# A change to a kernel

A Trainium2 kernel in Tile. Each change is traced through the code before it is run; then its result is given, and at the end why.

## The reference

~~~python
import math
import jax, jax.numpy as jnp
from jax import lax
import numpy as np
D_MODEL = 1024
BATCH = 1
SEQ = 512
DEPTH = 1
N_MEM = 256
D_FF = 2816
D_CONV = D_MODEL
CONV_WIDTH = 31
D_SGU = D_MODEL
SGU_GROUPS = 4
CHUNK = 128
X_HEADS = 4
X_HEAD_DIM = D_MODEL // X_HEADS
D_IN = 2 * D_CONV + 2 * D_SGU + 2 * D_MODEL
EPS_RMS = 1e-6
EPS_LN = 1e-5
kernel_name = "hybrid_conformer_gmlp_memxattn_block"
def rms_norm(x, g):
    xf = x.astype(jnp.float32)
    y = xf * lax.rsqrt(jnp.mean(xf * xf, axis=-1, keepdims=True) + EPS_RMS)
    return (y * g.astype(jnp.float32)).astype(x.dtype)
def layer_norm(x, g, b):
    xf = x.astype(jnp.float32)
    mu = jnp.mean(xf, axis=-1, keepdims=True)
    xc = xf - mu
    var = jnp.mean(xc * xc, axis=-1, keepdims=True)
    y = xc * lax.rsqrt(var + EPS_LN)
    return (y * g.astype(jnp.float32) + b.astype(jnp.float32)).astype(x.dtype)
def swiglu(x, w_gu, w_down):
    gu = x @ w_gu
    g, u = jnp.split(gu, 2, axis=-1)
    return (jax.nn.silu(g) * u) @ w_down
def causal_depthwise_conv(a, w, b):
    c = a.shape[-1]
    y = lax.conv_general_dilated(
        a, w.astype(a.dtype)[:, None, :],
        window_strides=(1,), padding=[(CONV_WIDTH - 1, 0)],
        dimension_numbers=("NWC", "WIO", "NWC"),
        feature_group_count=c)
    return y + b.astype(a.dtype)
def conformer_conv_branch(a_val, a_gate, conv_w, conv_b, ln_g, ln_b, w_a_out):
    a = a_val * jax.nn.sigmoid(a_gate)
    a = causal_depthwise_conv(a, conv_w, conv_b)
    a = jax.nn.silu(layer_norm(a, ln_g, ln_b))
    return a @ w_a_out
def spatial_gating_branch(u, v, ln_g, ln_b, sgu_w, sgu_b, w_b_out):
    bsz, s, _ = u.shape
    u = jax.nn.gelu(u)
    v = layer_norm(jax.nn.gelu(v), ln_g, ln_b)
    n_chunks = s // CHUNK
    gd = D_SGU // SGU_GROUPS
    vc = v.reshape(bsz, n_chunks, CHUNK, SGU_GROUPS, gd)
    mask = jnp.tril(jnp.ones((CHUNK, CHUNK), dtype=bool))
    w_s = jnp.where(mask[None], sgu_w, 0.0).astype(v.dtype)
    mixed = jnp.einsum("gts,bcsgd->bctgd", w_s, vc)
    mixed = mixed + jnp.transpose(sgu_b)[None, None, :, :, None].astype(v.dtype)
    out = u * mixed.reshape(bsz, s, D_SGU)
    return out @ w_b_out
def memory_cross_attention(xn, memn, w_q, w_kv, w_o):
    bsz, s, _ = xn.shape
    q = (xn @ w_q).reshape(bsz, s, X_HEADS, X_HEAD_DIM)
    kv = memn @ w_kv
    k, v = jnp.split(kv, 2, axis=-1)
    k = k.reshape(bsz, N_MEM, X_HEADS, X_HEAD_DIM)
    v = v.reshape(bsz, N_MEM, X_HEADS, X_HEAD_DIM)
    scores = jnp.einsum("bshd,bmhd->bhsm", q.astype(jnp.float32), k.astype(jnp.float32))
    p = jax.nn.softmax(scores * (1.0 / math.sqrt(X_HEAD_DIM)), axis=-1).astype(v.dtype)
    o = jnp.einsum("bhsm,bmhd->bshd", p, v).reshape(bsz, s, D_MODEL)
    return o @ w_o
def setup_inputs(seed: int = 0) -> dict:
    key = jax.random.key(seed)
    ks = jax.random.split(key, 32)
    def dense(k, shape, fan_in):
        return jax.random.normal(k, shape, jnp.float32) * (fan_in ** -0.5)
    def gain(k, shape):
        return 1.0 + 0.02 * jax.random.normal(k, shape, jnp.float32)
    def small(k, shape):
        return 0.02 * jax.random.normal(k, shape, jnp.float32)
    L = DEPTH
    return {
        "x": jax.random.normal(ks[0], (BATCH, SEQ, D_MODEL), jnp.float32),
        "mem": jax.random.normal(ks[1], (BATCH, N_MEM, D_MODEL), jnp.float32),
        "ffn1_norm": gain(ks[2], (L, D_MODEL)),
        "ffn1_w_gu": dense(ks[3], (L, D_MODEL, 2 * D_FF), D_MODEL),
        "ffn1_w_down": dense(ks[4], (L, D_FF, D_MODEL), D_FF),
        "mix_norm": gain(ks[5], (L, D_MODEL)),
        "w_in": dense(ks[6], (L, D_MODEL, D_IN), D_MODEL),
        "b_in": small(ks[7], (L, D_IN)),
        "conv_w": dense(ks[8], (L, CONV_WIDTH, D_CONV), CONV_WIDTH),
        "conv_b": small(ks[9], (L, D_CONV)),
        "conv_ln_g": gain(ks[10], (L, D_CONV)),
        "conv_ln_b": small(ks[11], (L, D_CONV)),
        "w_a_out": dense(ks[12], (L, D_CONV, D_MODEL), D_CONV),
        "sgu_ln_g": gain(ks[13], (L, D_SGU)),
        "sgu_ln_b": small(ks[14], (L, D_SGU)),
        "sgu_w": dense(ks[15], (L, SGU_GROUPS, CHUNK, CHUNK), CHUNK),
        "sgu_b": gain(ks[16], (L, SGU_GROUPS, CHUNK)),
        "w_b_out": dense(ks[17], (L, D_SGU, D_MODEL), D_SGU),
        "w_out": dense(ks[18], (L, D_MODEL, D_MODEL), D_MODEL),
        "xattn_norm": gain(ks[19], (L, D_MODEL)),
        "mem_norm": gain(ks[20], (L, D_MODEL)),
        "w_q": dense(ks[21], (L, D_MODEL, D_MODEL), D_MODEL),
        "w_kv": dense(ks[22], (L, D_MODEL, 2 * D_MODEL), D_MODEL),
        "w_o": dense(ks[23], (L, D_MODEL, D_MODEL), D_MODEL),
        "ffn2_norm": gain(ks[24], (L, D_MODEL)),
        "ffn2_w_gu": dense(ks[25], (L, D_MODEL, 2 * D_FF), D_MODEL),
        "ffn2_w_down": dense(ks[26], (L, D_FF, D_MODEL), D_FF),
        "final_norm": gain(ks[27], (D_MODEL,)),
    }
def reference(x, mem, ffn1_norm, ffn1_w_gu, ffn1_w_down, mix_norm, w_in, b_in,
              conv_w, conv_b, conv_ln_g, conv_ln_b, w_a_out,
              sgu_ln_g, sgu_ln_b, sgu_w, sgu_b, w_b_out, w_out,
              xattn_norm, mem_norm, w_q, w_kv, w_o,
              ffn2_norm, ffn2_w_gu, ffn2_w_down, final_norm):
    split_at = [D_CONV, 2 * D_CONV, 2 * D_CONV + D_SGU, 2 * D_CONV + 2 * D_SGU,
                2 * D_CONV + 2 * D_SGU + D_MODEL]
    h = x
    for l in range(DEPTH):
        h = h + 0.5 * swiglu(rms_norm(h, ffn1_norm[l]), ffn1_w_gu[l], ffn1_w_down[l])
        n = rms_norm(h, mix_norm[l])
        p = n @ w_in[l] + b_in[l]
        a_val, a_gate, b_u, b_v, g_a, g_b = jnp.split(p, split_at, axis=-1)
        y_a = conformer_conv_branch(a_val, a_gate, conv_w[l], conv_b[l],
                                    conv_ln_g[l], conv_ln_b[l], w_a_out[l])
        y_b = spatial_gating_branch(b_u, b_v, sgu_ln_g[l], sgu_ln_b[l],
                                    sgu_w[l], sgu_b[l], w_b_out[l])
        merged = jax.nn.sigmoid(g_a) * y_a + jax.nn.sigmoid(g_b) * y_b
        h = h + merged @ w_out[l]
        h = h + memory_cross_attention(rms_norm(h, xattn_norm[l]), rms_norm(mem, mem_norm[l]),
                                       w_q[l], w_kv[l], w_o[l])
        h = h + 0.5 * swiglu(rms_norm(h, ffn2_norm[l]), ffn2_w_gu[l], ffn2_w_down[l])
    return rms_norm(h, final_norm)
_drawn_inputs = setup_inputs
def setup_inputs(seed=0):
    import zlib
    import numpy as np
    out = dict(_drawn_inputs(seed))
    spreads = {}
    factors = {'ffn1_norm': 6.219,
     'mix_norm': 4.545,
     'b_in': 4.824,
     'conv_b': 16.87,
     'conv_ln_g': 49.438,
     'conv_ln_b': 47.773,
     'sgu_ln_g': 21.979,
     'sgu_ln_b': 22.479,
     'sgu_b': 8.0,
     'xattn_norm': 8.0,
     'mem_norm': 8.0,
     'ffn2_norm': 24.282,
     'final_norm': 30.436}
    for name, (base, spread) in spreads.items():
        noise = np.random.default_rng([zlib.crc32(name.encode()), seed]).standard_normal(out[name].shape)
        drawn = base * np.exp(spread * noise) if base else spread * noise
        out[name] = __import__('jax').numpy.asarray(drawn.astype(out[name].dtype))
    for name, factor in factors.items():
        out[name] = (out[name] * factor).astype(out[name].dtype)
    return out
~~~

## The kernel

This version passes the check below.

~~~python
import math
from collections import deque
from contextlib import ExitStack
import concourse.bass as bass
import concourse.tile as tile
from concourse import mybir
from concourse.masks import make_identity
from concourse._compat import with_exitstack
F32 = mybir.dt.float32
F32R = mybir.dt.float32r
AF = mybir.ActivationFunctionType
ALU = mybir.AluOpType
PSUM = bass.MemoryType.PSUM
P = 128
D = 1024
T = 512
NM = 256
DT = D // P
TT = T // P
MT = NM // P
DFF = 2816
FT = DFF // P
CW = 31
GROUPS = 4
GD = D // GROUPS
HEADS = 4
HD = D // HEADS
EPS_RMS = 1e-6
EPS_LN = 1e-5
MM_US, SPLIT_US, OP_US = 0.65, 1.14, 0.66
VECS = [("ffn1_norm", 8), ("mix_norm", 8), ("xattn_norm", 8), ("mem_norm", 8), ("ffn2_norm", 8),
        ("final_norm", 8), ("conv_b", 8), ("conv_ln_g", 8), ("conv_ln_b", 8), ("b_in", 32),
        ("conv_w", 8 * CW), ("sgu_b", GROUPS)]
VOFF, _o = {}, 0
for _n, _w in VECS:
    VOFF[_n] = _o
    _o += _w
NV = _o
@with_exitstack
def conformer_layer(ctx: ExitStack, tc: tile.TileContext, xT, memT, vecs, rows, w_gu1, w_dn1, w_in_f, w_in_t,
                    w_a, w_b, sgu_wT, w_out, w_q, w_k, w_v, w_o, w_gu2, w_dn2, outT):
    nc = tc.nc
    V, S, G, PE = nc.vector, nc.scalar, nc.gpsimd, nc.tensor
    const = ctx.enter_context(tc.tile_pool(name="const", bufs=1))
    wpool = ctx.enter_context(tc.tile_pool(name="wpool", bufs=1))
    tmp = ctx.enter_context(tc.tile_pool(name="tmp", bufs=1))
    big = ctx.enter_context(tc.tile_pool(name="big", bufs=1))
    ps = ctx.enter_context(tc.tile_pool(name="ps", bufs=6, space=PSUM))
    ps2 = ctx.enter_context(tc.tile_pool(name="ps2", bufs=2, space=PSUM))
    vec = const.tile([P, NV], F32, name="vec")
    h = const.tile([P, DT, T], F32, name="h")
    xhi = const.tile([P, DT, T], F32R, name="xhi")
    xlo = const.tile([P, DT, T], F32R, name="xlo")
    xh = [xhi[:, k, :] for k in range(DT)]
    xl = [xlo[:, k, :] for k in range(DT)]
    ident = const.tile([P, P], F32, name="ident")
    ones = const.tile([P, P], F32, name="ones")
    avg = const.tile([P, P], F32, name="avg")
    mhalf = const.tile([P, TT], F32, name="mhalf")
    make_identity(nc, ident)
    G.memset(ones, 1.0)
    G.memset(avg, 1.0 / D)
    G.memset(mhalf, -0.5)
    def col(name, i):
        return vec[:, VOFF[name] + i:VOFF[name] + i + 1]
    def ev(name, n=T, dt=F32):
        return tmp.tile([P, n], dt, tag="ev", name=name, bufs=5)
    def wfetch(srcs, name):
        raw = wpool.tile([P, 1024], F32, tag="raw", name=name, bufs=4)
        n = 0
        for src in srcs:
            m = src.shape[1] * src.shape[2]
            nc.sync.dma_start(out=raw[:, n:n + m], in_=src.rearrange("p k c -> p (k c)"))
            n += m
        return raw[:, :n]
    def wsplit(raw, c, name):
        n = raw.shape[1]
        hi = wpool.tile([P, 1024], F32R, tag="whi", name=name + "h", bufs=3)[:, :n]
        lo = wpool.tile([P, 1024], F32R, tag="wlo", name=name + "l", bufs=3)[:, :n]
        S.copy(out=hi, in_=raw)
        V.tensor_tensor(out=lo, in0=raw, in1=hi.bitcast(F32), op=ALU.subtract)
        return hi.rearrange("p (k c) -> p k c", c=c), lo.rearrange("p (k c) -> p k c", c=c)
    def wload(src, name):
        return wsplit(wfetch([src], name), src.shape[2], name)
    def mm3(out, whi, wlo, ahi, alo, start, stop):
        PE.matmul(out, whi, ahi, start=start, stop=False)
        PE.matmul(out, whi, alo, start=False, stop=False)
        PE.matmul(out, wlo, ahi, start=False, stop=stop)
    steps = deque()
    room = [None]
    def spend(us):
        if room[0] is not None:
            room[0] = min(room[0], 4.0) - us
            while steps and room[0] > 0:
                used = next(steps[0], None)
                if used is None:
                    steps.popleft()
                else:
                    room[0] -= used
    def spend_all():
        while steps:
            for _ in steps.popleft():
                pass
        room[0] = None
    def new_ps(name):
        return ps.tile([P, T], F32, tag="mm", name=name)
    def part(acc, wsrc, ahi, alo, k0, k1, name):
        nk = wsrc.shape[1]
        whi, wlo = wload(wsrc[:, k0:k1, :], f"{name}w{k0}")
        for k in range(k0, k1):
            mm3(acc, whi[:, k - k0, :], wlo[:, k - k0, :], ahi[k], alo[k], k == 0, k == nk - 1)
        spend(SPLIT_US - MM_US * (k1 - k0) * acc.shape[1] / T)
    def linear(wsrc, ahi, alo, name, n=T):
        nk = wsrc.shape[1]
        acc = new_ps(name)[:, :n]
        for k0 in range(0, nk, 8):
            part(acc, wsrc, ahi, alo, k0, min(nk, k0 + 8), name)
        return acc
    def linear_pair(wsrcs, ahi, alo, name):
        accs = [new_ps(f"{name}{i}") for i in range(2)]
        for k0 in range(0, DT, DT // 2):
            ks = slice(k0, k0 + DT // 2)
            whi, wlo = wsplit(wfetch([w[:, ks, :] for w in wsrcs], f"{name}w{k0}"), P, f"{name}w{k0}")
            for k in range(k0, k0 + DT // 2):
                for i in range(2):
                    c = i * DT // 2 + k - k0
                    mm3(accs[i], whi[:, c, :], wlo[:, c, :], ahi[k], alo[k], k == 0, k == DT - 1)
        return accs
    def linear_rows(wsrc, ahi, alo, ntok, name):
        nk = wsrc.shape[1]
        accs = [new_ps(f"{name}{t}") for t in range(ntok)]
        for k0 in range(0, nk, 2):
            whi, wlo = wload(wsrc[:, k0:k0 + 2, :], f"{name}w{k0}")
            for k in (k0, k0 + 1):
                for t in range(ntok):
                    a_h, a_l = ahi[k][:, t * P:(t + 1) * P], alo[k][:, t * P:(t + 1) * P]
                    PE.matmul(accs[t], a_h, whi[:, k - k0, :], start=k == 0, stop=False)
                    PE.matmul(accs[t], a_h, wlo[:, k - k0, :], start=False, stop=False)
                    PE.matmul(accs[t], a_l, whi[:, k - k0, :], start=False, stop=k == nk - 1)
            spend(SPLIT_US - MM_US * 2 * ntok)
        return accs
    def split(hi, lo, src):
        S.copy(out=hi, in_=src)
        V.tensor_tensor(out=lo, in0=src, in1=hi.bitcast(F32), op=ALU.subtract)
    def split_scaled(hi, lo, src, g):
        S.activation(hi, src, AF.Copy, scale=g)
        V.scalar_tensor_tensor(out=lo, in0=src, scalar=g, in1=hi.bitcast(F32), op0=ALU.mult, op1=ALU.subtract)
    def add_square(acc, src, first):
        if first:
            S.activation(acc, src, AF.Square)
        else:
            sq = ev("sq", acc.shape[1])
            S.activation(sq, src, AF.Square)
            V.tensor_tensor(out=acc, in0=acc, in1=sq, op=ALU.add)
    def pow_mhalf(ms, n, name):
        r = tmp.tile([P, TT], F32, tag="rcol", name=name, bufs=3)[:, :n]
        G.tensor_tensor(out=r, in0=ms, in1=mhalf[:, :n], op=ALU.pow)
        return r
    def rstat(accs, n, eps, name, copy=True):
        nt = n // P
        pc = ps2.tile([P, T], F32, tag="st", name=name + "c")[:, :nt]
        for t in range(nt):
            for i, acc in enumerate(accs):
                PE.matmul(pc[:, t:t + 1], acc[:, t * P:(t + 1) * P], avg[:, 0:1], start=i == 0, stop=i == len(accs) - 1)
        ms = tmp.tile([P, TT], F32, tag="ms", name=name + "m", bufs=2)[:, :nt]
        V.tensor_scalar(out=ms, in0=pc, scalar1=eps, scalar2=None, op0=ALU.add)
        rc = pow_mhalf(ms, nt, name + "r")
        dg = ev(name + "d", n)
        for t in range(nt):
            V.tensor_scalar(out=dg[:, t * P:(t + 1) * P], in0=ident, scalar1=rc[:, t:t + 1], scalar2=None, op0=ALU.mult)
        pb = ps2.tile([P, T], F32, tag="st", name=name + "b")[:, :n]
        PE.matmul(pb, ones, dg, start=True, stop=True)
        if not copy:
            return rc, pb
        rb = tmp.tile([P, n], F32, tag=f"rb{n}", name=name + "rb", bufs=1)
        S.copy(out=rb, in_=pb)
        return rc, rb
    def split_x(m, g):
        split_scaled(xhi[:, m, :], xlo[:, m, :], h[:, m, :], col(g, m))
    def prep(m, g, acc):
        split_x(m, g)
        add_square(acc, h[:, m, :], m == 0)
    def new_acc(name):
        return tmp.tile([P, T], F32, tag="acc", name=name, bufs=1)
    def slot(name, dt=F32):
        return big.tile([P, T], dt, tag="s", name=name, bufs=50)
    def pair(name):
        return slot(name + "h", F32R), slot(name + "l", F32R)
    def gate_up(pg, pu, rb, j):
        g1 = ev("g1")
        V.tensor_tensor(out=g1, in0=pg, in1=rb, op=ALU.mult)
        s1 = ev("s1")
        S.activation(s1, g1, AF.Silu)
        u1 = ev("u1")
        V.tensor_tensor(out=u1, in0=pu, in1=rb, op=ALU.mult)
        f = ev("f")
        V.tensor_tensor(out=f, in0=s1, in1=u1, op=ALU.mult)
        hi, lo = pair(f"f{j}")
        split(hi, lo, f)
        return hi, lo
    def ffn_up(w_gu, rb, first=()):
        f = [gate_up(pg, pu, rb, j) for j, (pg, pu) in enumerate(first)]
        for j in range(len(first), FT):
            pg = linear(w_gu[j], xh, xl, f"g{j}")
            pu = linear(w_gu[FT + j], xh, xl, f"u{j}")
            f.append(gate_up(pg, pu, rb, j))
        return [a for a, _ in f], [b for _, b in f]
    def add_half(m, pd, ts=slice(0, T)):
        V.scalar_tensor_tensor(out=h[:, m, ts], in0=pd, scalar=0.5, in1=h[:, m, ts], op0=ALU.mult, op1=ALU.add)
    HF = DT // 2
    raws = []
    for k in range(DT):
        nc.sync.dma_start(out=h[:, k, :], in_=xT[:, k, :])
        if k == 0:
            nc.sync.dma_start(out=vec, in_=vecs)
        if k % 2 == 0:
            j, k0 = k // 2 % 2, k // HF * HF
            raws.append(wfetch([w_gu1[j][:, k0:k0 + HF, :], w_gu1[FT + j][:, k0:k0 + HF, :]], f"first{k}"))
    firsts = [(new_ps(f"fg{j}"), new_ps(f"fu{j}")) for j in range(2)]
    ws = []
    for k in range(DT):
        split_x(k, "ffn1_norm")
        if k % HF < 2:
            ws.append(wsplit(raws[len(ws)], P, f"first{k}"))
        if k % HF == 0:
            continue
        for kk in (k - 1, k) if k % HF == 1 else (k,):
            for j in range(2):
                whi, wlo = ws[kk // HF * 2 + j]
                for i in range(2):
                    c = i * HF + kk % HF
                    mm3(firsts[j][i], whi[:, c, :], wlo[:, c, :], xh[kk], xl[kk], kk == 0, kk == DT - 1)
    acc = new_acc("acc0")
    for k in range(DT):
        add_square(acc, h[:, k, :], k == 0)
    _, rb = rstat([acc], T, EPS_RMS, "n1")
    fh, fl = ffn_up(w_gu1, rb, firsts)
    mh, ml = [], []
    macc = tmp.tile([P, NM], F32, tag="macc", name="macc", bufs=1)
    def mem_operands(k0):
        raw = wfetch([memT[:, k0:k0 + HF, :]], f"mem{k0}")
        for k in range(HF):
            if k % 2 == 0:
                hi, lo = pair(f"m{k0 + k}")
            c = slice(k % 2 * NM, (k % 2 + 1) * NM)
            m = raw[:, k * NM:(k + 1) * NM]
            split_scaled(hi[:, c], lo[:, c], m, col("mem_norm", k0 + k))
            add_square(macc, m, k0 + k == 0)
            mh.append(hi[:, c])
            ml.append(lo[:, c])
    acc = new_acc("acc1")
    for m in range(DT):
        add_half(m, linear(w_dn1[m], fh, fl, f"d{m}"))
        add_square(acc, h[:, m, :], m == 0)
        if m in (2, 4):
            mem_operands((m - 2) // 2 * HF)
    mrc, mrb = rstat([macc], NM, EPS_RMS, "nm")
    kts = []
    def key(m):
        if m % 2 == 0:
            kts.append(slot(f"kt{m}"))
        pk = linear(w_k[m], mh, ml, f"pk{m}", n=NM)
        V.tensor_tensor(out=kts[-1][:, m % 2 * NM:(m % 2 + 1) * NM], in0=pk, in1=mrb, op=ALU.mult)
        spend(OP_US / 2)
    for m in range(6):
        key(m)
        if m == 1:
            _, rb = rstat([acc], T, EPS_RMS, "n2")
            for k in range(DT):
                t = ev("xn")
                V.scalar_tensor_tensor(out=t, in0=h[:, k, :], scalar=col("mix_norm", k), in1=rb, op0=ALU.mult,
                                       op1=ALU.mult)
                split(xh[k], xl[k], t)
    csum = slot("csum")
    aps, cv = [], []
    def conv(i0):
        cs = [slot(f"cv{i0 + n}") for n in range(2)]
        cv.extend(cs)
        for back in range(CW):
            for n in range(2):
                i = i0 + n
                o, w = cs[n][:, back:], col("conv_w", i * CW + CW - 1 - back)
                if back == 0:
                    S.activation(o, aps[i], AF.Identity, scale=w, bias=col("conv_b", i))
                else:
                    V.scalar_tensor_tensor(out=o, in0=aps[i][:, :T - back], scalar=w, in1=o, op0=ALU.mult, op1=ALU.add)
                    yield OP_US
        if i0 == 0:
            V.tensor_tensor(out=csum, in0=cs[0], in1=cs[1], op=ALU.add)
        else:
            for n in range(2):
                V.tensor_tensor(out=csum, in0=csum, in1=cs[n], op=ALU.add)
        yield OP_US
    room[0] = 0
    for i in range(DT):
        pv = linear(w_in_f[i], xh, xl, f"av{i}")
        pg = linear(w_in_f[DT + i], xh, xl, f"ag{i}")
        g1 = ev("ag1")
        S.activation(g1, pg, AF.Sigmoid, bias=col("b_in", 8 + i))
        ap = slot(f"ap{i}")
        V.scalar_tensor_tensor(out=ap, in0=pv, scalar=col("b_in", i), in1=g1, op0=ALU.add, op1=ALU.mult)
        aps.append(ap)
        spend(OP_US)
        if i % 2:
            steps.append(conv(i - 1))
    wsr = slot("wsr")
    nc.gpsimd.dma_start(out=wsr, in_=sgu_wT.rearrange("s g t -> s (g t)"))
    wsr3 = wsr.rearrange("s (g t) -> s g t", g=GROUPS)
    G.affine_select(out=wsr3, in_=wsr3, compare_op=ALU.is_ge, fill=0.0, base=0, pattern=[[0, GROUPS], [1, P]],
                    channel_multiplier=-1)
    wsh, wsl = pair("ws")
    split(wsh, wsl, wsr)
    def row(i, half, name):
        t = slot(name)
        nc.gpsimd.dma_start(out=t, in_=rows[i:i + 1, half * T:(half + 1) * T].partition_broadcast(P))
        return t
    def token_major(which):
        out = [[None, None] for _ in range(TT)]
        for half in range(2):
            br = row(which, half, f"br{which}{half}")
            accs = linear_rows(w_in_t[2 * which + half], xh, xl, TT, f"r{which}{half}")
            for t in range(TT):
                o = slot(f"uv{which}{half}{t}")
                V.tensor_tensor(out=o, in0=accs[t], in1=br, op=ALU.add)
                S.activation(o, o, AF.Gelu_apprx_tanh)
                out[t][half] = o
            spend(TT * OP_US)
        return out
    vb = token_major(1)
    gr = [row(2, i, f"gr{i}") for i in range(2)]
    bb = [row(3, i, f"bb{i}") for i in range(2)]
    def norm_v():
        for t in range(TT):
            st = tmp.tile([P, 2, 6], F32, tag="st6", name="st", bufs=2)
            for half in range(2):
                V.bn_stats(out=st[:, half, :], in_=vb[t][half])
                yield OP_US
            mv = tmp.tile([P, 2], F32, tag="mv", name="mv", bufs=2)
            V.bn_aggr(out=mv, in_=st)
            va = tmp.tile([P, 1], F32, tag="va", name="va", bufs=2)
            V.tensor_scalar(out=va, in0=mv[:, 1:2], scalar1=EPS_LN, scalar2=None, op0=ALU.add)
            rs = pow_mhalf(va, 1, "rs")
            for half in range(2):
                V.scalar_tensor_tensor(out=vb[t][half], in0=vb[t][half], scalar=mv[:, 0:1], in1=gr[half],
                                       op0=ALU.subtract, op1=ALU.mult)
                yield OP_US
            for half in range(2):
                V.scalar_tensor_tensor(out=vb[t][half], in0=vb[t][half], scalar=rs, in1=bb[half], op0=ALU.mult,
                                       op1=ALU.add)
                yield OP_US
    steps.appendleft(norm_v())
    ub = token_major(0)
    def split_v(half, t):
        vh, vl = pair("v")
        split(vh, vl, vb[t][half])
        spend(OP_US)
        return vh, vl
    def mix(half, t, vh, vl):
        pm = new_ps("pm")
        for g2 in range(2):
            gs = slice(g2 * GD, (g2 + 1) * GD)
            ws = slice((2 * half + g2) * P, (2 * half + g2 + 1) * P)
            mm3(pm[:, gs], wsh[:, ws], wsl[:, ws], vh[:, gs], vl[:, gs], True, True)
        for g2 in range(2):
            gs = slice(g2 * GD, (g2 + 1) * GD)
            V.scalar_tensor_tensor(out=ub[t][half][:, gs], in0=pm[:, gs], scalar=col("sgu_b", 2 * half + g2),
                                   in1=ub[t][half][:, gs], op0=ALU.add, op1=ALU.mult)
        spend(OP_US)
    obh, obl = [], []
    def transposed_u(k):
        pt = ps2.tile([P, T], F32, tag="st", name="pt")
        for t in range(TT):
            PE.transpose(pt[:, t * P:(t + 1) * P], ub[t][k // 4][:, (k % 4) * P:(k % 4 + 1) * P], ident)
        hi, lo = pair(f"ob{k}")
        split(hi, lo, pt)
        obh.append(hi)
        obl.append(lo)
        spend(OP_US)
    vts = [[None, None], [None, None]]
    def value(half):
        accs = linear_rows(w_v[half], mh, ml, MT, f"pv{half}")
        for t in range(MT):
            vts[t][half] = slot(f"vt{half}{t}")
            S.activation(vts[t][half], accs[t], AF.Copy, scale=mrc[:, t:t + 1])
    nv = split_v(0, 0)
    rest = [lambda m=m: key(m) for m in range(6, DT)] + [lambda: value(0), lambda: None, lambda: value(1)]
    for m in range(DT):
        if m < len(rest):
            rest[m]()
        v = nv
        if m + 1 < DT:
            nv = split_v((m + 1) // TT, (m + 1) % TT)
        mix(m // TT, m % TT, *v)
        if m >= TT:
            transposed_u(m - TT)
    for k in range(TT, DT):
        transposed_u(k)
    tb = []
    for m in range(DT):
        pg = linear(w_in_f[3 * DT + m], xh, xl, f"gb{m}")
        g1 = ev("gb1")
        S.activation(g1, pg, AF.Sigmoid, bias=col("b_in", 24 + m))
        py = linear(w_b[m], obh, obl, f"yb{m}")
        tb.append(slot(f"tb{m}"))
        V.tensor_tensor(out=tb[m], in0=py, in1=g1, op=ALU.mult)
        spend(OP_US)
    def gate_a(m):
        pg = linear(w_in_f[2 * DT + m], xh, xl, f"ga{m}")
        g1 = slot(f"sga{m}")
        S.activation(g1, pg, AF.Sigmoid, bias=col("b_in", 16 + m))
        return g1
    sga = [gate_a(m) for m in range(2)]
    spend_all()
    pmean = ps2.tile([P, T], F32, tag="st", name="pmean")
    PE.matmul(pmean, avg, csum, start=True, stop=True)
    mean = ev("mean")
    S.copy(out=mean, in_=pmean)
    csq = new_acc("csq")
    for i in range(DT):
        V.tensor_tensor(out=cv[i], in0=cv[i], in1=mean, op=ALU.subtract)
        add_square(csq, cv[i], i == 0)
    _, rln = rstat([csq], T, EPS_LN, "nc")
    sga += [gate_a(m) for m in range(2, DT)]
    aah, aal = [], []
    for i in range(DT):
        V.tensor_tensor(out=cv[i], in0=cv[i], in1=rln, op=ALU.mult)
        y = ev("lny")
        S.activation(y, cv[i], AF.Identity, scale=col("conv_ln_g", i), bias=col("conv_ln_b", i))
        sg = ev("lns")
        S.activation(sg, y, AF.Sigmoid)
        V.tensor_tensor(out=y, in0=y, in1=sg, op=ALU.mult)
        hi, lo = pair(f"aa{i}")
        split(hi, lo, y)
        aah.append(hi)
        aal.append(lo)
    mgh, mgl = [], []
    py01 = linear_pair([w_a[0], w_a[1]], aah, aal, "ya")
    for m in range(DT):
        py = py01[m] if m < 2 else linear(w_a[m], aah, aal, f"ya{m}")
        g1 = ev("ga1")
        V.tensor_tensor(out=g1, in0=py, in1=sga[m], op=ALU.mult)
        V.tensor_tensor(out=g1, in0=g1, in1=tb[m], op=ALU.add)
        hi, lo = pair(f"mg{m}")
        split(hi, lo, g1)
        mgh.append(hi)
        mgl.append(lo)
    for m in range(DT):
        po = linear(w_out[m], mgh, mgl, f"o{m}")
        if m == 0:
            acc = new_acc("acc2")
        V.tensor_tensor(out=h[:, m, :], in0=po, in1=h[:, m, :], op=ALU.add)
        prep(m, "xattn_norm", acc)
    rc, rb = rstat([acc], T, EPS_RMS, "n3")
    acc = new_acc("acc3")
    oh, ol = [], []
    scale = 1.0 / math.sqrt(HD)
    HT = HD // P
    kh, kl = [], []
    for i in range(DT // 2):
        hi, lo = pair(f"k{i}")
        split(hi, lo, kts[i])
        for c in (slice(0, NM), slice(NM, 2 * NM)):
            kh.append(hi[:, c])
            kl.append(lo[:, c])
    vh, vl = [[None, None], [None, None]], [[None, None], [None, None]]
    for half in range(2):
        for t in range(MT):
            vh[t][half], vl[t][half] = pair(f"vm{half}{t}")
            split(vh[t][half], vl[t][half], vts[t][half])
    def query(i):
        pq = linear(w_q[i], xh, xl, f"pq{i}")
        t = ev("qt")
        V.tensor_tensor(out=t, in0=pq, in1=rb, op=ALU.mult)
        hi, lo = pair(f"q{i}")
        split(hi, lo, t)
        return hi, lo
    def softmax(hd):
        out = []
        for t2 in range(0, TT, 2):
            sc = ps2.tile([P, 2, NM], F32, tag="st", name="sc")
            for u in range(2):
                ts = slice((t2 + u) * P, (t2 + u + 1) * P)
                for i in range(HT):
                    k = hd * HT + i
                    mm3(sc[:, u, :], q[k][0][:, ts], q[k][1][:, ts], kh[k], kl[k], i == 0, i == HT - 1)
            mx = tmp.tile([P, 4, 2], F32, tag="mx", name="mx", bufs=4)
            V.reduce_max(out=mx[:, 0, :], in_=sc, axis=mybir.AxisListType.X)
            V.tensor_scalar(out=mx[:, 1, :], in0=mx[:, 0, :], scalar1=-scale, scalar2=None, op0=ALU.mult)
            pr = slot("pr")
            for u in range(2):
                S.activation(pr[:, u * NM:(u + 1) * NM], sc[:, u, :], AF.Exp, scale=scale, bias=mx[:, 1, u:u + 1],
                             accum_out=mx[:, 2, u:u + 1])
            V.reciprocal(out=mx[:, 3, :], in_=mx[:, 2, :])
            for u in range(2):
                e = pr[:, u * NM:(u + 1) * NM]
                V.tensor_scalar(out=e, in0=e, scalar1=mx[:, 3, u:u + 1], scalar2=None, op0=ALU.mult)
                out.append(e)
        return out
    def transposed(pr):
        out = []
        for j in range(MT):
            pt = ps2.tile([P, T], F32, tag="st", name="ptt")
            for t in range(TT):
                PE.transpose(pt[:, t * P:(t + 1) * P], pr[t][:, j * P:(j + 1) * P], ident)
            hi, lo = pair("p")
            split(hi, lo, pt)
            out.append((hi, lo))
        return out
    def weighted(hd, p):
        for i in range(HT):
            k = hd * HT + i
            po = new_ps("po")
            kc = slice(k % 4 * P, (k % 4 + 1) * P)
            for j in range(MT):
                mm3(po, vh[j][k // 4][:, kc], vl[j][k // 4][:, kc], p[j][0], p[j][1], j == 0, j == MT - 1)
            hi, lo = pair(f"oo{k}")
            split(hi, lo, po)
            oh.append(hi)
            ol.append(lo)
    po = [None] * DT
    def attn_out(m, k0, k1):
        if k0 == 0:
            po[m] = new_ps(f"wo{m}")
        part(po[m], w_o[m], oh, ol, k0, k1, f"wo{m}")
        if k1 == DT:
            V.tensor_tensor(out=h[:, m, :], in0=po[m], in1=h[:, m, :], op=ALU.add)
            prep(m, "ffn2_norm", acc)
    q = {}
    def fill(i):
        if i < DT:
            q[i] = query(i)
        elif i == DT:
            attn_out(0, 0, 4)
        else:
            attn_out(i - DT, 0, 6)
    for i in range(3):
        fill(i)
    for hd in range(HEADS):
        pr = softmax(hd)
        fill(2 * hd + 3)
        p = transposed(pr)
        fill(2 * hd + 4)
        weighted(hd, p)
    attn_out(0, 4, 6)
    attn_out(3, 0, 6)
    attn_out(0, 6, 8)
    for m in range(1, 4):
        attn_out(m, 6, 8)
    for m in range(4, DT):
        attn_out(m, 0, 8)
    _, rb = rstat([acc], T, EPS_RMS, "n4")
    fh, fl = ffn_up(w_gu2, rb)
    acc = new_acc("acc4")
    last = DT - 1
    for m in range(last):
        add_half(m, linear(w_dn2[m], fh, fl, f"d{m}"))
        add_square(acc, h[:, m, :], m == 0)
        S.activation(h[:, m, :], h[:, m, :], AF.Copy, scale=col("final_norm", m))
    ws = [wload(w_dn2[last][:, k0:min(FT, k0 + 8), :], f"dl{k0}") for k0 in range(0, FT, 8)]
    for i in range(2):
        ts = slice(i * T // 2, (i + 1) * T // 2)
        pd = new_ps(f"dl{i}")[:, :T // 2]
        for k in range(FT):
            whi, wlo = ws[k // 8]
            mm3(pd, whi[:, k % 8, :], wlo[:, k % 8, :], fh[k][:, ts], fl[k][:, ts], k == 0, k == FT - 1)
        add_half(last, pd, ts)
        sq = ev("sq", T // 2)
        S.activation(sq, h[:, last, ts], AF.Square)
        _, pb = rstat([acc[:, ts], sq], T // 2, EPS_RMS, f"nf{i}", copy=False)
        S.activation(h[:, last, ts], h[:, last, ts], AF.Copy, scale=col("final_norm", last))
        for m0, m1 in ((0, 3), (3, 6), (6, DT)):
            V.tensor_tensor(out=h[:, m0:m1, ts], in0=h[:, m0:m1, ts],
                            in1=pb.unsqueeze(1).to_broadcast([P, m1 - m0, T // 2]), op=ALU.mult)
            nc.sync.dma_start(out=outT[:, m0:m1, ts], in_=h[:, m0:m1, ts])
def kernel(**inputs):
    import numpy as np
    import concourse.bacc as bacc
    from concourse.bass_utils import run_bass_kernel_spmd
    a = {k: np.asarray(v) for k, v in inputs.items()}
    def feat(v, n):
        return v.reshape(n, P).T
    def cols(w):
        k, n = w.shape
        return np.ascontiguousarray(w.reshape(k // P, P, n // P, P).transpose(2, 1, 0, 3))
    def wide(w):
        k, n = w.shape
        return np.ascontiguousarray(w.reshape(k // P, P, n // T, T).transpose(2, 1, 0, 3))
    def tokT(x):
        n = x.shape[0]
        return np.ascontiguousarray(x.reshape(n, DT, P).transpose(2, 1, 0))
    w_in, b_in = a["w_in"][0], a["b_in"][0]
    parts = {n: feat(a[n].reshape(-1), DT) for n in ("ffn1_norm", "mix_norm", "xattn_norm", "mem_norm", "ffn2_norm",
                                                     "final_norm", "conv_b", "conv_ln_g", "conv_ln_b")}
    parts["b_in"] = feat(np.concatenate([b_in[:2 * D], b_in[4 * D:]]), 32)
    parts["conv_w"] = a["conv_w"][0].reshape(CW, DT, P).transpose(2, 1, 0).reshape(P, DT * CW)
    parts["sgu_b"] = a["sgu_b"][0].T
    arrays = {
        "xT": tokT(a["x"][0]),
        "memT": tokT(a["mem"][0]),
        "vecs": np.ascontiguousarray(np.concatenate([parts[n] for n, _ in VECS], axis=1)),
        "rows": np.ascontiguousarray(np.stack([b_in[2 * D:3 * D], b_in[3 * D:4 * D], a["sgu_ln_g"][0], a["sgu_ln_b"][0]])),
        "w_gu1": cols(a["ffn1_w_gu"][0]),
        "w_dn1": cols(a["ffn1_w_down"][0]),
        "w_in_f": cols(np.concatenate([w_in[:, :2 * D], w_in[:, 4 * D:]], axis=1)),
        "w_in_t": wide(w_in[:, 2 * D:4 * D]),
        "w_a": cols(a["w_a_out"][0]),
        "w_b": cols(a["w_b_out"][0]),
        "sgu_wT": np.ascontiguousarray(a["sgu_w"][0].transpose(2, 0, 1)),
        "w_out": cols(a["w_out"][0]),
        "w_q": cols(a["w_q"][0]),
        "w_k": cols(a["w_kv"][0][:, :D]),
        "w_v": wide(a["w_kv"][0][:, D:]),
        "w_o": cols(a["w_o"][0]),
        "w_gu2": cols(a["ffn2_w_gu"][0]),
        "w_dn2": cols(a["ffn2_w_down"][0]),
    }
    nc = bacc.Bacc("TRN2", target_bir_lowering=False, num_devices=1)
    args = [nc.dram_tensor(n, v.shape, F32, kind="ExternalInput").ap() for n, v in arrays.items()]
    out = nc.dram_tensor("outT", [P, DT, T], F32, kind="ExternalOutput").ap()
    with tile.TileContext(nc, schedule_with_timeline_sim=True) as tc:
        conformer_layer(tc, *args, out)
    r = run_bass_kernel_spmd(nc, [arrays], core_ids=[0])
    y = np.asarray(r.results[0]["outT"])
    return np.ascontiguousarray(y.transpose(2, 1, 0).reshape(1, T, D))
~~~

## The check

Each version is built for the chip and then run in the instruction-level simulator with its race detector on. The run must end, and the outputs must be finite and agree with the reference within bounds. A version can fail by a data race, a semaphore race, a deadlock, NaN or inf, wrong values, a read of memory that it has not written, or a refusal by the build. The simulator fills memory that was never written with NaN and refuses most reads of bytes that still belong to an earlier tile. Tile gives a tile its slot at its first write; tiles of one tag take their slots in the order in which the code first writes them, while other ready work may be reordered; a deadlock over slots is found when the kernel is built.

## Change 1, to the kernel above

~~~diff
--- before.py
+++ after.py
@@ -97,6 +97,8 @@
                     steps.popleft()
                 else:
                     room[0] -= used
+                    if len(steps) > 1:
+                        steps[0], steps[1] = steps[1], steps[0]
     def spend_all():
         while steps:
             for _ in steps.popleft():
@@ -272,24 +274,20 @@
                                        op1=ALU.mult)
                 split(xh[k], xl[k], t)
     csum = slot("csum")
-    aps, cv = [], []
-    def conv(i0):
-        cs = [slot(f"cv{i0 + n}") for n in range(2)]
-        cv.extend(cs)
+    aps, cv, done = [], {}, []
+    def conv(i):
+        c = slot(f"cv{i}")
+        cv[i] = c
         for back in range(CW):
-            for n in range(2):
-                i = i0 + n
-                o, w = cs[n][:, back:], col("conv_w", i * CW + CW - 1 - back)
-                if back == 0:
-                    S.activation(o, aps[i], AF.Identity, scale=w, bias=col("conv_b", i))
-                else:
-                    V.scalar_tensor_tensor(out=o, in0=aps[i][:, :T - back], scalar=w, in1=o, op0=ALU.mult, op1=ALU.add)
-                    yield OP_US
-        if i0 == 0:
-            V.tensor_tensor(out=csum, in0=cs[0], in1=cs[1], op=ALU.add)
-        else:
-            for n in range(2):
-                V.tensor_tensor(out=csum, in0=csum, in1=cs[n], op=ALU.add)
+            o, w = c[:, back:], col("conv_w", i * CW + CW - 1 - back)
+            if back == 0:
+                S.activation(o, aps[i], AF.Identity, scale=w, bias=col("conv_b", i))
+            else:
+                V.scalar_tensor_tensor(out=o, in0=aps[i][:, :T - back], scalar=w, in1=o, op0=ALU.mult, op1=ALU.add)
+                yield OP_US
+        done.append(c)
+        if len(done) > 1:
+            V.tensor_tensor(out=csum, in0=done[0] if len(done) == 2 else csum, in1=c, op=ALU.add)
         yield OP_US
     room[0] = 0
     for i in range(DT):
@@ -301,8 +299,7 @@
         V.scalar_tensor_tensor(out=ap, in0=pv, scalar=col("b_in", i), in1=g1, op0=ALU.add, op1=ALU.mult)
         aps.append(ap)
         spend(OP_US)
-        if i % 2:
-            steps.append(conv(i - 1))
+        steps.append(conv(i))
     wsr = slot("wsr")
     nc.gpsimd.dma_start(out=wsr, in_=sgu_wT.rearrange("s g t -> s (g t)"))
     wsr3 = wsr.rearrange("s (g t) -> s g t", g=GROUPS)
@@ -383,7 +380,12 @@
             vts[t][half] = slot(f"vt{half}{t}")
             S.activation(vts[t][half], accs[t], AF.Copy, scale=mrc[:, t:t + 1])
     nv = split_v(0, 0)
-    rest = [lambda m=m: key(m) for m in range(6, DT)] + [lambda: value(0), lambda: None, lambda: value(1)]
+    sgb = {}
+    def gate_b(m):
+        pg = linear(w_in_f[3 * DT + m], xh, xl, f"gb{m}")
+        sgb[m] = slot(f"sgb{m}")
+        S.activation(sgb[m], pg, AF.Sigmoid, bias=col("b_in", 24 + m))
+    rest = [lambda m=m: key(m) for m in range(6, DT)] + [lambda m=m: gate_b(m) for m in range(DT - 2)]
     for m in range(DT):
         if m < len(rest):
             rest[m]()
@@ -394,22 +396,18 @@
         if m >= TT:
             transposed_u(m - TT)
     for k in range(TT, DT):
+        if k % 2 == 0:
+            gate_b(TT + k // 2)
         transposed_u(k)
-    tb = []
     for m in range(DT):
-        pg = linear(w_in_f[3 * DT + m], xh, xl, f"gb{m}")
-        g1 = ev("gb1")
-        S.activation(g1, pg, AF.Sigmoid, bias=col("b_in", 24 + m))
         py = linear(w_b[m], obh, obl, f"yb{m}")
-        tb.append(slot(f"tb{m}"))
-        V.tensor_tensor(out=tb[m], in0=py, in1=g1, op=ALU.mult)
+        V.tensor_tensor(out=sgb[m], in0=py, in1=sgb[m], op=ALU.mult)
         spend(OP_US)
     def gate_a(m):
         pg = linear(w_in_f[2 * DT + m], xh, xl, f"ga{m}")
         g1 = slot(f"sga{m}")
         S.activation(g1, pg, AF.Sigmoid, bias=col("b_in", 16 + m))
         return g1
-    sga = [gate_a(m) for m in range(2)]
     spend_all()
     pmean = ps2.tile([P, T], F32, tag="st", name="pmean")
     PE.matmul(pmean, avg, csum, start=True, stop=True)
@@ -420,7 +418,9 @@
         V.tensor_tensor(out=cv[i], in0=cv[i], in1=mean, op=ALU.subtract)
         add_square(csq, cv[i], i == 0)
     _, rln = rstat([csq], T, EPS_LN, "nc")
-    sga += [gate_a(m) for m in range(2, DT)]
+    sga = [gate_a(m) for m in range(DT)]
+    for half in range(2):
+        value(half)
     aah, aal = [], []
     for i in range(DT):
         V.tensor_tensor(out=cv[i], in0=cv[i], in1=rln, op=ALU.mult)
@@ -439,7 +439,7 @@
         py = py01[m] if m < 2 else linear(w_a[m], aah, aal, f"ya{m}")
         g1 = ev("ga1")
         V.tensor_tensor(out=g1, in0=py, in1=sga[m], op=ALU.mult)
-        V.tensor_tensor(out=g1, in0=g1, in1=tb[m], op=ALU.add)
+        V.tensor_tensor(out=g1, in0=g1, in1=sgb[m], op=ALU.add)
         hi, lo = pair(f"mg{m}")
         split(hi, lo, g1)
         mgh.append(hi)
~~~

### Trace

**Step 1. The diff by hunks.**
- `spend`: after each paid step, `steps[0]` and `steps[1]` swap. This touches the deque order, and so the place of every generator's instructions in the program.
- `conv(i)`: one channel tile per generator, `cv` becomes a dict, and `done` drives `csum`. Tag "s".
- Projection loop: `steps.append(conv(i))` on every trip.
- `rest`: values leave it, `gate_b(0..5)` enter; `sgb` tiles of tag "s" hold the sigmoid.
- Transpose tail: `gate_b(6)` and `gate_b(7)` at k = 4 and 6.
- `w_b` loop: multiplies in place into `sgb[m]`; `tb` goes.
- `sga` is wholly after `rstat(... "nc")`, followed by `value(0)` and `value(1)`.
- The merge reads `sgb[m]`.

**Step 2. The csum chain.** Do the convs finish in an order that `csum` can bear? The first finisher writes nothing. The second writes `csum = done[0] + c`. Later ones add in place. Every conv appends itself once, and `spend_all()` drains the rest before `PE.matmul(pmean, avg, csum...)`. All eight enter, and `cv[i]` is keyed by index, so the later loops find the right tile. `aps[i]` is appended before `steps.append(conv(i))`. This part is sound.

**Step 3. Does the swap change when norm_v runs?** `steps.appendleft(norm_v())` used to mean that norm_v was exhausted before any conv. Now it alternates with whatever is second. Nothing forces it to finish before `split_v` reads `vb`, so budget alone decides. norm_v has six yields per t, 24 in all. For t = 3: step 19 and 20 are `bn_stats`, 21 is (v-mean)*g for half 0, 22 the same for half 1, 23 is `*rs + bb` for half 0, and 24 the same for half 1. `split_v(0, 3)` needs step 23 to have been issued.

**Step 4. The budget up to norm_v.** A full `linear` of eight k-tiles calls spend(1.14 - 5.2) = +4.06; each step costs 0.66. For i = 0: room 4.06, then 4 + 4.06 = 8.06, then 4 - 0.66 = 3.34, with the deque empty. From then on the deque never empties and room before a spend never exceeds 4, so cumulative income can be compared with 0.66 times the steps. Peaks at the end of the two linears:
- i=1: 11.46, 18 steps
- i=2: 18.92, 29
- i=3: 26.38, 40
- i=4: 33.84, 52
- i=5: 41.30, 63
- i=6: 48.76, 74
- i=7: 56.22, 86

Each trip then loses 0.66, leaving 55.56. `token_major(1)` gives 4 x 4.06 = 16.24 per half and takes 2.64: peak 71.80 (109 steps), down to 69.16, peak 85.40 (130 steps), down to 82.76.

**Step 5. The deque at that moment.** Each conv has 31 paid steps.
- c0 alone takes 18.
- To step 29: c0 24, c1 5. To 40: c0 29, c1 11.
- To 52: c0 ends and is popped, c1 17, c2 4. To 74: c1 28, c2 15.
- To 86: c1 ends, c2 21, c3 3.
- To 109: c2 ends, c3 15, c4 1, front c4. To 130: c4 12, c3 25, front c3.

The deque becomes [N, c3, c4, ...].

**Step 6. token_major(0).** Income peaks at 82.76 + 16.24 = 99.00, falls to 96.36, peaks at 112.60, and falls to 109.96. The 99.00 sits on 150 x 0.66, so rounding may give one step early there, but the second peak fixes the total at 171 (112.86) either way. Steps 131 to 142 are N1..N6 alternating with c3 26..31. Step 143 is N7. The exhausted c3 is popped unpaid, so step 144 is N8. Then c4 takes odd steps and N even ones: step 170 is N21, and step 171 is c4. With the old order 41 steps would have covered all 24; here norm_v stands at 21.

**Step 7. The mixing loop.** `split_v(0, 0)` reads a finished t = 0 tile and leaves income 109.30.
- m=0: `key(6)` has n = 256, so +1.46, then -0.33; `split_v(0,1)` and `mix` take 1.32. Result 109.11, peak 110.76, no step runs.
- m=1: `key(7)`, peak 110.57, then 108.92, no step.
- m=2: `gate_b(0)` gives +4.06, so 112.98 against 112.86 paid. Room is 0.12 and exactly one step runs: step 172, N22, half 1's first operation.
- Then `nv = split_v(0, 3)` executes `split(vh, vl, vb[3][0])`.

N23 would be step 174, which needs income above 173 x 0.66 = 114.18. The shortfall is 1.2, far above rounding. So `vb[3][0]` is read as (v - mean)*g, without `*rs + bb`. N23 is issued later and changes `vb[3][0]` after its only reader. Tile orders accesses in trace order, so this is a cleanly ordered read of stale content: no race, no unwritten bytes, no NaN.

**Step 8. How large is the error?** Groups 0 and 1 of chunk 3, tokens 384 to 511, enter `mix` unscaled. With `mix_norm` scaled by 4.545, gelu(v) has a spread of a few units, so rs is well below 1, around 0.4. The mixed values are off by a factor of more than two for a quarter of the tokens over half of the features. They pass through `w_b` and `w_out` into h. That cannot hide in rounding.

**Step 9. The other half.** `split_v(1, 3)` comes at m = 6. By m = 3 income peaks at 115.72 (176 steps), so N23 and N24 have been issued by then. Half 1 is right.

**Step 10. Slots of tag "s".** Could the build block first on 50 slots? `mh`/`ml` now keep 8 until `value(1)`. At transpose k = 7: memory 8, `kts` 4, `csum` 1, convs 10 (two active), `sgb` 8, `ub` half 1 4, `ob` 16, total 51. The four `ub` tiles are last read by PE transposes into `pt`, before that pair's `split` writes, so they free first and 47 remain. At m = 0: 8+4+1+10+2+7+4+8+4 = 48. During `w_b`: 47. After `rstat`, with `sga` and `vts`: 40. In the merge: about 42. No cycle.

**Step 11. In-place sgb and gates.** `V.tensor_tensor(out=sgb[m], in0=py, in1=sgb[m])` has one PSUM input and one SBUF input, elementwise on equal ranges, with fp32 output to SBUF. `gate_b` writes all eight: 0..5 in the loop (`rest` has length 8), 6 and 7 in the tail, before the `w_b` loop. `value` writes `vts` before the attention split reads it, and `mrc` persists, with no later tile of tag "rcol" needing its slot beyond the three buffers: "n2r", the "rs" tiles and "ncr" rotate through the other two. This closes.

**Step 12. Weighing.** The certain fault is the read of half-normalised `vb[3][0]` by `split_v(0, 3)`, fixed by the trace order and so present on every schedule. No build refusal or slot cycle precedes it. The forecast is finite outputs that differ from the reference.

Verdict before the run: it gives wrong values (chance of passing: 4 in 100).

### Result

The version gave wrong values.

~~~text
output 0 (1, 512, 1024): relative error 3.146e-01 (under 2e-2 is asked for); farthest at (0, 447, 43): 29.3300838470459 for -64.00222778320312
~~~

## Trying a fix

Step 7 found it: `split_v(0, 3)` reads `vb[3][0]` before `norm_v` issues step N23. The farthest element, token 447, lies in that chunk (384 to 511), and 3.146e-01 against 2e-2 suits step 8. `norm_v` must be exhausted before the first `split_v`.

~~~diff
--- before.py
+++ after.py
@@ -346,5 +346,6 @@
                                        op1=ALU.add)
                 yield OP_US
-    steps.appendleft(norm_v())
+    vnorm = norm_v()
+    steps.appendleft(vnorm)
     ub = token_major(0)
     def split_v(half, t):
@@ -380,4 +381,6 @@
             vts[t][half] = slot(f"vt{half}{t}")
             S.activation(vts[t][half], accs[t], AF.Copy, scale=mrc[:, t:t + 1])
+    for _ in vnorm:
+        pass
     nv = split_v(0, 0)
     sgb = {}
~~~

Every `split_v` now follows all 24 steps of `norm_v` in program order, whatever the budget. The exhausted generator left in `steps` yields None and is popped by `spend` or `spend_all`. The swap, the single-channel convolutions and the gates stay. The three drained steps are unpaid, so convolutions advance slightly earlier; still at most two are active, so the peak of tag "s" keeps its count. A second hidden value error is the remaining risk. Chance of passing: 93 in 100.

The patched version passed the check.

The pass confirms that exhausting `norm_v` before `nv = split_v(0, 0)` suffices and that no second fault shows in the check; the patched version was not run on a chip. It cures the fault and keeps the swap and the single-channel convs. What it gives up is the budgeted interleaving of whatever `norm_v` has left there. Letting `spend` swap only convs would restore its priority, but would leave its end to the budget.

## Why change 1 failed

The rule that decides comes from the code: Python trace order fixes which value a reader gets, and Tile only keeps that order. Before the change no line forced `norm_v` to finish either; it was protected by staying in front until exhausted. A chip would execute the failing version's instructions in the same dependency order and give wrong values too (not run).

The trace in hindsight. The forecast was right, by the real cause. Step 7 decided it, resting on the counts of steps 4 to 6, which hold when recounted. The sum for m = 0 in step 10 is two too high: only c4 is an active conv there, so the convs hold 9 slots, not 10, and `gr[0]` was last read by N21, so the sum is 46, not 48; nothing rests on it. The failing run ended with finite values, so the slots of step 10 and the `mrc` question of step 11 brought no refusal or deadlock, and the pass of the patched version bears out their values too. The size in step 8 was an estimate; the measured relative error bears out that rounding cannot explain it. No second fault was named, and none appeared once the first was mended.

To carry over. When a change reorders generators whose steps are released by a time budget, count the steps issued before each later reader of their results, and look for a line that drains the generator before that reader.
